# A change to a kernel

A Trainium2 kernel in Tile for eight cores. Each change is traced through the code before it is run; then its result is given, and at the end why.

## The inputs

From the reference program:

~~~python
D_MODEL = 1024
BATCH = 1
SEQ = 128
DEPTH = 2
DEC_BATCH = 1
DEC_SEQ = 256
PAST_LEN = 128
GRID_W = 64
N_HEADS = 8
N_KV_HEADS = 2
HEAD_DIM = 64
ATTN_W = N_HEADS * HEAD_DIM
KV_W = N_KV_HEADS * HEAD_DIM
POOL_WINDOWS = (2, 4, 8, 16)
POOL_GROUPS = len(POOL_WINDOWS)
POOL_GROUP_W = 128
POOL_W = POOL_GROUPS * POOL_GROUP_W
A_IN_W = ATTN_W + 2 * KV_W + POOL_W
MIX_W = ATTN_W + POOL_W
CONV_W = D_MODEL
CONV_K = 3
PEER_HEADS = 8
PEER_NKEYS = 128
PEER_EXPERTS = PEER_NKEYS * PEER_NKEYS
PEER_TOPK = 16
PEER_DK = 128
PEER_BLOCK = 128
Q_BLOCK = 128
ROPE_THETA = 10000.0
N_ATTN_LAYERS = (DEPTH + 1) // 2
N_CONV_LAYERS = DEPTH // 2
EPS = 1e-6
kernel_name = "hybrid_diffusion_attn_pool_conv_peer_step"
_drawn_inputs = setup_float32
def setup_float32(seed: int = 0) -> dict:
    key = jax.random.key(0)
    ks = jax.random.split(key, 24)
    def nrm(k, shape, s):
        return jax.random.normal(k, shape, jnp.float32) * s
    D = D_MODEL
    return {
        "x_prompt": nrm(ks[0], (BATCH, SEQ, D), 1.0),
        "x_sample": nrm(ks[1], (DEC_BATCH, DEC_SEQ, D), 1.0),
        "cache_k": nrm(ks[2], (DEC_BATCH, N_ATTN_LAYERS, PAST_LEN, N_KV_HEADS, HEAD_DIM), 1.0),
        "cache_v": nrm(ks[3], (DEC_BATCH, N_ATTN_LAYERS, PAST_LEN, N_KV_HEADS, HEAD_DIM), 1.0),
        "c": nrm(ks[4], (DEC_BATCH, D), 1.0),
        "c_ctx": nrm(ks[5], (D,), 1.0),
        "mod_w": nrm(ks[6], (DEPTH, D, 6 * D), 0.5 * D ** -0.5),
        "mod_b": nrm(ks[7], (DEPTH, 6 * D), 0.02),
        "norm1_g": 1.0 + nrm(ks[8], (DEPTH, D), 0.02),
        "norm2_g": 1.0 + nrm(ks[9], (DEPTH, D), 0.02),
        "a_in_w": nrm(ks[10], (N_ATTN_LAYERS, D, A_IN_W), D ** -0.5),
        "a_out_w": nrm(ks[11], (N_ATTN_LAYERS, MIX_W, D), MIX_W ** -0.5),
        "q_norm_g": 1.0 + nrm(ks[12], (N_ATTN_LAYERS, HEAD_DIM), 0.02),
        "k_norm_g": 1.0 + nrm(ks[13], (N_ATTN_LAYERS, HEAD_DIM), 0.02),
        "pool_w": nrm(ks[14], (N_ATTN_LAYERS, POOL_GROUPS, POOL_GROUP_W, POOL_GROUP_W), POOL_GROUP_W ** -0.5),
        "pool_scale": 0.5 + nrm(ks[15], (N_ATTN_LAYERS, POOL_W), 0.1),
        "c_in_w": nrm(ks[16], (N_CONV_LAYERS, D, 3 * CONV_W), D ** -0.5),
        "c_conv_w": nrm(ks[17], (N_CONV_LAYERS, CONV_K, CONV_W), CONV_K ** -0.5),
        "c_out_w": nrm(ks[18], (N_CONV_LAYERS, CONV_W, D), CONV_W ** -0.5),
        "peer_wq": nrm(ks[19], (DEPTH, D, PEER_HEADS * 2 * PEER_DK), D ** -0.5),
        "peer_subkeys": nrm(ks[20], (DEPTH, 2, PEER_NKEYS, PEER_DK), PEER_DK ** -0.5),
        "peer_u": nrm(ks[21], (DEPTH, PEER_EXPERTS, D), D ** -0.5),
        "peer_v": nrm(ks[22], (DEPTH, PEER_EXPERTS, D), 0.5),
        "final_g": 1.0 + nrm(ks[23], (D,), 0.02),
    }
def setup_float32(seed=0):
    import zlib
    import numpy as np
    out = dict(_drawn_inputs(seed))
    spreads = {}
    factors = {'cache_k': 3.857,
     'cache_v': 3.38,
     'norm1_g': 2.959,
     'norm2_g': 3.024,
     'q_norm_g': 8.0,
     'k_norm_g': 2.819,
     'final_g': 2.918}
    for name, (base, spread) in spreads.items():
        noise = np.random.default_rng([zlib.crc32(name.encode()), seed]).standard_normal(out[name].shape)
        drawn = base * np.exp(spread * noise) if base else spread * noise
        out[name] = __import__('jax').numpy.asarray(drawn.astype(out[name].dtype))
    for name, factor in factors.items():
        out[name] = (out[name] * factor).astype(out[name].dtype)
    return out
def setup_inputs():
    return {k: jnp.asarray(v).astype(jnp.bfloat16) for k, v in setup_float32(0).items()}
~~~

## The kernel

This version passes the check below. Parts that the changes do not touch are left out, as marked.

~~~python
import numpy as np
from concourse import mybir, bass
from concourse.kernels.custom_comms.mesh import tile_mesh_einops_device
BF = mybir.dt.bfloat16
F32 = mybir.dt.float32
F16 = mybir.dt.float16
I32 = mybir.dt.int32
OP = mybir.AluOpType
AF = mybir.ActivationFunctionType
AX = mybir.AxisListType
SH = ("core_a", "core_b", "hbm")
GROUPS = [list(range(8))]
EPS = 1e-6
# ... lines 14 to 55 left out
    for g, win in enumerate((2, 4, 8, 16)):
# ... lines 57 to 64 left out
def _body(tc, ins, outs):
    nc = tc.nc
    V, S, P, T = nc.vector, nc.scalar, nc.gpsimd, nc.tensor
# ... lines 68 to 70 left out
    NT = (16, 32)
    NA = (128, 256)
    A, B = 0, 1
# ... lines 74 to 83 left out
    with tc.sbuf_pool(name="sb", bufs=1) as sb, \
# ... lines 85 to 87 left out
        def pt(shape, dt, tag, name):
            return ps.tile(shape, dt, tag=tag, name=name, bufs=banks[tag])
        crow = sb.tile([16, 128], BF, name="crow")
        nc.sync.dma_start(out=crow[0:8, :], in_=ins["c_ctx"].rearrange("(k p) -> k p", p=128))
        S.dma_start(out=crow[8:16, :], in_=ins["c"][0].rearrange("(k p) -> k p", p=128))
# ... lines 93 to 102 left out
        m0 = m0p.__enter__()
# ... lines 104 to 109 left out
        def uvt(name):
            return sb.tile([128, 2048], BF, name=name, tag="uv", bufs=16)
# ... lines 112 to 122 left out
        one_a = sb.tile([128, 1], F32, name="one_a")
        V.memset(one_a[:], 0.0)
        warm = sb.tile([128, 1], F32, name="warm")
        S.activation(warm[:], one_a[:], AF.Exp)
        ident = sb.tile([128, 128], BF, name="ident")
        V.memset(ident[:], 0.0)
        P.affine_select(ident[:], ident[:], pattern=[[-1, 128]], compare_op=OP.not_equal, fill=1.0, base=0,
                        channel_multiplier=1)
        identh = sb.tile([128, 128], F16, name="identh")
        V.tensor_copy(identh[:], ident[:])
        ones = sb.tile([128, 128], BF, name="ones")
        V.memset(ones[:], 1.0)
        nrange = sb.tile([128, 1], F32, name="nrange")
        V.memset(nrange[:], -VAL_RANGE / 2)
        def preload(func):
            S.activation(warm[:], one_a[:], func)
        cp_ = pt([128, 16], BF, "tr", "cp_")
        T.transpose(cp_[:], crow[:], ident[0:16, 0:16])
        cvec = sb.tile([128, 16], F32, name="cvec")
        V.tensor_copy(cvec[:], cp_[:])
        sg = sb.tile([128, 16], F32, name="sg")
        S.activation(sg[:], cvec[:], AF.Exp, scale=-1.0)
        V.tensor_scalar(sg[:], sg[:], 1.0, None, OP.add)
        V.reciprocal(sg[:], sg[:])
        sc = sb.tile([128, 8, 2], F16, name="sc")
        V.tensor_tensor(sc[:].rearrange("p k s -> p s k"), cvec[:].rearrange("p (s k) -> p s k", s=2),
                        sg[:].rearrange("p (s k) -> p s k", s=2), OP.mult)
        vp = pt([128, 128], BF, "tr", "vp")
        T.transpose(vp[:], vrow[:], ident[:])
        vec = sb.tile([128, 128], F32, name="vec")
# ... lines 153 to 155 left out
        V.tensor_scalar(vec[:, rows["n1"]:rows["fg"] + 8], vec[:, rows["n1"]:rows["fg"] + 8], 32.0, None, OP.mult)
        def rsq(out, in_, n):
            w = in_.shape[-1]
            v = wk.tile([128, w], F32, name="rsv", tag=f"rsv{w}")
            V.tensor_scalar(v[:], in_, n * EPS, None, OP.add)
            S.activation(v[:], v[:], AF.Sqrt)
            V.reciprocal(out, v[:])
        mods, late = {}, {}
        def modulation(l, modw):
            mp = pt([128, 6, 2], F32, "sc", f"mp{l}")
            for m in range(6):
                for k in range(8):
                    T.matmul(mp[:, m, :], lhsT=modw[m // 2][:, k, (m % 2) * 128:(m % 2) * 128 + 128], rhs=sc[:, k, :],
                             start=(k == 0), stop=(k == 7))
            mine = sb.tile([128, 6, 2], F32, name=f"mine{l}")
            late["mine"] = V.tensor_tensor(mine[:], mp[:],
                            vcol("mod_b", 6 * l, 6 * l + 6).unsqueeze(2).to_broadcast([128, 6, 2]), OP.add)
            ma = sb.tile([128, 8, 12], F32, name=f"ma{l}")
            exch(ma[:], mine[:].rearrange("p m s -> p (m s)"), repeat="R p f -> S p R f")
            return ma
        def modulation_b(l, ma):
            mv = ma[:].rearrange("p r (m s) -> p (r m) s", s=2).rearrange("p (t k) s -> p t k s", k=8)
            sca = sb.tile([128, 2, 8, 2], F32, name=f"sca{l}")
            for n, key in ((0, "n1"), (1, "n2")):
                i = V.scalar_tensor_tensor(sca[:, n], mv[:, 3 * n + 1], 1.0,
                                       vcol(key, 8 * l, 8 * l + 8).unsqueeze(2).to_broadcast([128, 8, 2]),
                                       OP.add, OP.mult)
            mods[l] = (mv, sca)
            return i
        def mvec(l, t, s):
            mv, sca = mods[l]
            src = sca[:, t // 3] if t % 3 == 1 else mv[:, t]
            return src[:, :, s:s + 1].to_broadcast([128, 8, NT[s]])
        preload(AF.Sqrt)
        ss = m0.tile([128, 3], F32, name="ss")
# ... lines 191 to 204 stand in the diff
        rope = m0.tile([128, 2, 2, 64], F32, name="rope")
        nc.sync.dma_start(out=rope[:], in_=rope_c[:])
        ckv = m0.tile([128, 2, 64], BF, name="ckv")
        nc.sync.dma_start(out=ckv[:, 0, :], in_=ins["cache_k"][0, 0, :, 0, :])
        nc.sync.dma_start(out=ckv[:, 1, :], in_=ins["cache_v"][0, 0, :, 0, :])
        band = m0.tile([128, 640], F16, name="band")
        nc.sync.dma_start(out=band[:], in_=band_c[bass.ds(pid // 2, 1)].rearrange("a p f -> (a p) f"))
        poolw = m0.tile([128, 64], BF, name="poolw")
        nc.sync.dma_start(out=poolw[:], in_=ins["pool_w"][0, 0])
        pscb = m0.tile([128, 1], BF, name="pscb")
        nc.sync.dma_start(out=pscb[64:128, :], in_=ins["pool_scale"].rearrange("a p -> p a"))
        xo = m0.tile([48, 1024], BF, name="xo")
        nc.sync.dma_start(out=xo[0:16, :], in_=ins["x_prompt"][0, bass.ds(pid * 16, 16), :])
        nc.sync.dma_start(out=xo[16:48, :], in_=ins["x_sample"][0, bass.ds(pid * 32, 32), :])
        for t in (1, 2, 0):
            junk = m0.tile([128, 1024], BF, name="junk", tag="junk", bufs=2)
# ... lines 221 to 226 stand in the diff
                hp = pt([128, 2, 384], F16, ("tr", "tr", "sc", "g")[k // 2], f"hp{k}")
            hps.append(hp[:, k % 2, :])
        for t in (1, 2, 0):
            for k in range(8):
                T.transpose(hps[k][:, t * 128:t * 128 + 128], xs[:, t, k * 128:k * 128 + 128], identh[:])
        ramp = sb.tile([128, 128, 16], F16, name="ramp")
        P.iota(ramp[:], pattern=[[1, 128], [0, 16]], base=0, channel_multiplier=0,
# ... lines 234 to 239 stand in the diff
        V.tensor_copy(gain[:, 0, :], gp[:, 0:64])
        V.tensor_scalar(gain[:, 1, :], gp[:, 64:128], 8.0, None, OP.mult)
        psc = m0.tile([128, 1], F32, name="psc")
        V.tensor_copy(psc[64:128, :], pscb[64:128, :])
        vh = m0.tile([128, 4, 64], F16, name="vh")
        ckh = m0.tile([128, 64], F16, name="ckh")
        V.tensor_copy(ckh[:], ckv[:, 0, :])
        V.tensor_copy(vh[:, 3, :], ckv[:, 1, :])
        gc = m0.tile([128, 2, 2, 64], F32, name="gc")
        gs = m0.tile([128, 2, 2, 64], F32, name="gs")
        for t in range(2):
            P.tensor_tensor(gc[:, t], gain[:], rope[:, t, 0:1, :].to_broadcast([128, 2, 64]), OP.mult)
            for a in range(2):
                g4 = gain[:, a].rearrange("p (s h f) -> p s h f", s=2, h=2)
                o4 = gs[:, t, a].rearrange("p (s h f) -> p s h f", s=2, h=2)
# ... lines 255 to 272 stand in the diff
                un = sb.tile([128, 2, 1024], BF, name=f"un{l}_{c}", tag="un", bufs=3)
                d = nc.sync.dma_start(out=un[:], in_=ins["peer_u"][l, c * 256:c * 256 + 256].rearrange(
                    "(j p) d -> p j d", p=128))
                if on is not None:
                    gate(d, on)
                uns.append(un)
            def unit(c, j, eng):
                if j == 0:
                    uts.append(uvt(f"ut{l}_{c}")[:].rearrange("p (j k e) -> p j k e", j=2, k=8))
                un, ut = uns[c], uts[c]
                up = pt([128, 8, 128], BF, "tr", "up")
                for k in range(8):
                    T.transpose(up[:, k, :], un[:, j, k * 128:k * 128 + 128], ident[:])
                if eng == "V":
                    V.tensor_copy(ut[:, j], up[:])
                else:
                    S.copy(ut[:, j], up[:])
# ... lines 290 to 293 left out
        def scorew_load(l, on):
# ... lines 295 to 297 left out
            sk = sb.tile([128, 2, 128], BF, name=f"sk{l}", tag="sk")
            nc.sync.dma_start(out=sk[:], in_=ins["peer_subkeys"][l].rearrange("a e d -> e a d"))
            return wq, sk
        def scorew_units(l, wq, sk, eng):
            skT = sb.tile([128, 2, 128], BF, name=f"skT{l}", tag="skT")
            wqT = uvt(f"wqT{l}")[:].rearrange("p (a k e) -> p a k e", a=2, k=8)
            ws = sb.tile([128, 8, 256], F16, name=f"ws{l}", tag="ws")
            def copy(o, i):
                if eng == "V":
                    V.tensor_copy(o, i)
                else:
                    S.copy(o, i)
            def skt():
                skp = pt([128, 2, 128], BF, "tr", "skp")
                for a in range(2):
                    T.transpose(skp[:, a, :], sk[:, a, :], ident[:])
                copy(skT[:], skp[:])
            def wqt(a):
                wp = pt([128, 8, 128], BF, "tr", "wp")
                for k in range(8):
                    T.transpose(wp[:, k, :], wq[:, k, a * 128:a * 128 + 128], ident[:])
                copy(wqT[:, a], wp[:])
            def wsu(k):
                wsp = pt([128, 2, 2, 128], F32, "tr", "wsp")
# ... lines 322 to 324 left out
                copy(ws[:, k:k + 2, :], wsp[:].rearrange("p j a e -> p j (a e)"))
# ... lines 326 to 331 left out
        wq0, sk0 = scorew_load(0, mod0_done)
        sw0, ws0 = scorew_units(0, wq0, sk0, "S")
        wo0 = sb.tile([128, 8, 1024], BF, name="wo0", tag="wo")
        for h in range(2):
            gate(nc.sync.dma_start(out=wo0[64 * h:64 * h + 64],
                                   in_=ins["a_out_w"][0, 512 * h:512 * h + 512].rearrange("(r p) d -> p r d", p=64)),
                 mod0_done)
        uu0, uts0, uload = u_units(0, "S", mod0_done)
        for c in range(3):
            uload(c)
        last = {"i": mod0_done}
# ... lines 343 to 347 left out
            modw1.append(mw)
        for c in range(3):
            load_modw1(c)
        vts0, vts1 = [], []
        for c in range(2):
            load_v(0, c, vts0, mod0_done)
        for_u0 = iter(uu0)
        def fill(it, n=1):
            for _ in range(n):
# ... lines 357 to 384 stand in the diff
        o6 = t2[:].rearrange("p t a (s h f) -> p (t a s) h f", s=2, h=2)
# ... lines 386 to 437 stand in the diff
            S.activation(pr[:, t, 0:n], sps[t][:, 0:n], AF.Exp, bias=mx[:, t:t + 1], accum_out=zs[:, t:t + 1])
        def soft2(t):
# ... lines 440 to 485 stand in the diff
        x = {}
        off = (0, 16)
        def xtile(s, name):
            return sb.tile([128, 8, NT[s]], F32, name=f"x{name}{s}", tag=f"x{s}", bufs=2)
        for s in (B, A):
            x[s] = xtile(s, "0")
            V.tensor_copy(x[s][:], xp_[:, :, off[s]:off[s] + NT[s]])
        def ftile(s, name, dt=F32):
            return wk.tile([128, 8, NT[s]], dt, name=name, tag=f"{name}{s}", bufs=1)
        def gated_add(s, l, t, src, name):
            o = ftile(s, "go")
            V.tensor_tensor(o[:], src, mvec(l, t, s), OP.mult)
            xn = xtile(s, name)
            V.tensor_tensor(xn[:], x[s][:], o[:], OP.add)
            x[s] = xn
        def outproj(s, wo, l):
            yp = pt([128, 8, NT[s]], F32, "sc", f"oy{s}")
            for d in range(8):
                for r in range(8):
                    T.matmul(yp[:, d, :], lhsT=wo[:, r, d * 128:d * 128 + 128], rhs=mixr[s][:, r, :], start=(r == 0),
                             stop=(r == 7))
            gated_add(s, l, 2, yp[:], f"m{l}")
        def norm_a(s, gain_):
            xa = ftile(s, "xa")
            q = ftile(s, "nq", BF)
# ... lines 511 to 523 stand in the diff
            else:
                V.tensor_tensor(xa[:], xa[:], rb, OP.mult)
                V.tensor_tensor(out, xa[:], shift, OP.add)
# ... lines 527 to 535 stand in the diff
        def score_mm(s, ws):
            rt[s] = []
            for t in range(NA[s] // 128):
                sp = pt([128, 256], F32, "sc", "rsp")
                for k in range(8):
                    T.matmul(sp[:], lhsT=hall[s][:, k].rearrange("p r t -> p (r t)")[:, t * 128:t * 128 + 128],
                             rhs=ws[:, k, :], start=(k == 0), stop=(k == 7))
                rt[s].append(sp)
        def topk(s):
            nt = NA[s] // 128
            K16 = wk.tile([128, nt, 16], F32, name="K16", tag=f"K16{s}", bufs=1)
            for t in range(nt):
                sp = rt[s][t]
                se = wk.tile([128, 2, 128], F32, name="se", tag="se")
                V.scalar_tensor_tensor(se[:].rearrange("p a e -> p (a e)").bitcast(I32), sp[:].bitcast(I32), -128,
                                       iota[:], OP.bitwise_and, OP.bitwise_or)
                sv = wk.tile([128, 2, 16], F32, name="sv", tag="sv")
                se2 = wk.tile([128, 2, 128], F32, name="se2", tag="se2")
# ... lines 554 to 559 left out
                ix = wk.tile([128, 2, 16], I32, name="ix", tag="ix")
                V.tensor_scalar(ix[:, 0, :], sv[:, 0, :].bitcast(I32), 127, 7, OP.bitwise_and,
                                OP.logical_shift_left)
                V.tensor_scalar(ix[:, 1, :], sv[:, 1, :].bitcast(I32), 127, None, OP.bitwise_and)
                cd = wk.tile([128, 70], F32, name="cd", tag="cd")
                pay = wk.tile([128, 70], I32, name="pay", tag="pay")
                for src, dst, op in ((sv, cd, OP.add), (ix, pay, OP.bitwise_or)):
# ... lines 567 to 570 left out
                ct = wk.tile([128, 70], F32, name="ct", tag="ct")
                V.tensor_scalar(ct[:], cd[:], cd[:, 0:1], -VAL_RANGE, OP.subtract, OP.max)
                ki = wk.tile([128, 70], I32, name="ki", tag="ki")
                V.tensor_scalar(ki[:], ct[:], VAL_RANGE, VAL_ONE * 2 ** VAL_BITS, OP.add, OP.mult)
                kf = wk.tile([128, 70], F32, name="kf", tag="kf")
                V.scalar_tensor_tensor(kf[:].bitcast(I32), ki[:], -(2 ** VAL_BITS), pay[:], OP.bitwise_and,
                                       OP.bitwise_or)
                kf2 = wk.tile([128, 70], F32, name="kf2", tag="kf2")
# ... lines 579 to 582 left out
        def decode(s):
            nt = NA[s] // 128
            K16 = rt[s]
            ki16 = K16[:].bitcast(I32)
            dec = wk.tile([128, 2, nt, 16], I32, name="dec", tag=f"dec{s}", bufs=1)
            qv = wk.tile([128, nt, 16], I32, name="qv", tag=f"qv{s}", bufs=1)
            V.tensor_scalar(qv[:], ki16, VAL_BITS, None, OP.logical_shift_right)
            e = wk.tile([128, nt, 16], F32, name="e", tag=f"e{s}", bufs=1)
            th = wk.tile([128, nt, 16], F32, name="th", tag=f"th{s}", bufs=1)
            S.activation(th[:], qv[:], AF.Tanh, scale=0.5 / VAL_ONE, bias=nrange[:])
            V.tensor_scalar(dec[:, 0], ki16, 7, 127, OP.logical_shift_right, OP.bitwise_and)
            V.tensor_scalar(dec[:, 1], ki16, 127, None, OP.bitwise_and)
            tt = wk.tile([128, nt, 3, 16], F16, name="tt", tag=f"tt{s}", bufs=1)
            V.tensor_copy(tt[:, :, 0:2, :].rearrange("p t j k -> p j t k"), dec[:])
            V.tensor_scalar(e[:], th[:], -1.0, 1.0, OP.mult, OP.add)
            V.reciprocal(e[:], e[:])
            V.scalar_tensor_tensor(e[:], th[:], 1.0, e[:], OP.add, OP.mult)
            z = wk.tile([128, nt], F32, name="z", tag=f"z{s}", bufs=1)
            V.tensor_reduce(z[:], e[:], AX.X, OP.add)
            V.reciprocal(z[:], z[:])
            V.tensor_tensor(tt[:, :, 2, :], e[:], z[:].unsqueeze(2).to_broadcast([128, nt, 16]), OP.mult)
            rt[s] = tt
        hks = {}
        def hk_exch(s, l):
            nt = NA[s] // 128
            tp = pt([48, NA[s]], F16, "tr", "tp")
            for t in range(nt):
                T.transpose(tp[:, t * 128:t * 128 + 128], rt[s][:, t].rearrange("p j k -> p (j k)"), identh[:])
            ts = wk.tile([48, NA[s]], F16, name="ts", tag=f"ts{s}", bufs=1)
            V.tensor_copy(ts[:], tp[:])
            hks[s] = sb.tile([128, 3, NT[s]], F16, name=f"hk{l}{s}", tag=f"hk{s}")
            exch(hks[s][:], ts[:], s, rearrange="R (j k) (S t) -> S (R k) j t", sizes=dict(k=16))
        oab = {}
        def onehot(s, c):
            oa = pp.tile([128, 128, 16], F16, name="oa", tag="oa", bufs=2)
            ob = pp.tile([128, 128, 16], F16, name="ob", tag="ob", bufs=2)
            def bc(j):
                return hks[s][:, j, c * 16:c * 16 + 16].unsqueeze(1).to_broadcast([128, 128, 16])
            V.tensor_tensor(ob[:], ramp[:], bc(1), OP.is_equal)
            V.tensor_tensor(oa[:], ramp[:], bc(0), OP.is_equal)
            V.tensor_tensor(oa[:], oa[:], bc(2), OP.mult)
            oab[s, c] = (oa, ob)
        gsds = {}
        def gate_mm(s, c, n4):
            if n4 == 0:
                gsds[s, c] = pp.tile([128, 8, 16, 16], F16, name=f"gsd{s}{c}", tag="gsd", bufs=2)
            gv = gsds[s, c][:].rearrange("p s j n -> p n (s j)")
            oa, ob = oab[s, c]
            gp = pt([128, 4, 128], F32, "g", "gp")
            for n in range(4):
                T.matmul(gp[:, n, :], lhsT=ob[:, :, n4 * 4 + n], rhs=oa[:, :, n4 * 4 + n], start=True, stop=True)
            S.copy(gv[:, n4 * 4:n4 * 4 + 4, :], gp[:])
        grs = {}
        def gate_ex(s, c):
            gr = pp.tile([128, 8, 16, 16], F16, name=f"gr{s}{c}", tag="gr", bufs=3)
# ... lines 638 to 641 left out
        def u_step(s, uts):
            acts[s] = pp.tile([128, 16, 8, NT[s]], F16, name=f"act{s}", tag=f"act{s}")
            def step(j):
                up = pt([128, NA[s]], F32, "mm", "upp")
# ... lines 646 to 648 left out
                last["i"] = S.activation(acts[s][:, j].rearrange("p r t -> p (r t)"), up[:], AF.Gelu)
            return step
        def wmul(s, c):
            sl = slice(c * 16, c * 16 + 16)
            for j in range(0, 16, 8):
                a = acts[s][:, j:j + 8, :, sl].rearrange("p j r n -> p r j n")
                V.tensor_tensor(a, a, grs[s, c][:, :, j:j + 8, :], OP.mult)
        yrs = {}
        CD = (4, 2)
        def v_step(s, vts, l):
# ... lines 659 to 661 left out
            def step(d):
                c, i = d // cd, d % cd
                if i == 0:
                    cur["ys"] = sb.tile([128, 8, cd, NT[s]], F16, name=f"ys{s}", tag=f"ys{s}", bufs=2)
                ys = cur["ys"]
                vp = pt([128, NA[s]], F32, "mm", "vpp")
# ... lines 668 to 670 left out
                last["i"] = S.copy(ys[:, :, i, :], vp[:].rearrange("p (s t) -> p s t", s=8))
                if i == cd - 1:
                    yr = sb.tile([128, 8, cd, NT[s]], F16, name=f"yr{s}", tag=f"yr{s}", bufs=8 // cd)
# ... lines 674 to 676 left out
            return step
        def ysum_mm(s, cs):
            if cs[0] == 0:
                yrs[s, "p"] = pt([128, 8, NT[s]], F32, "sc", f"ysum{s}")
            ysum = yrs[s, "p"]
            cd = CD[s]
            for c in cs:
                for r in range(8):
                    T.matmul(ysum[:, cd * c:cd * c + cd, :], lhsT=identh[:], rhs=yrs[s][c][:, r], start=(r == 0),
                             stop=(r == 7))
# ... lines 687 to 700 stand in the diff
        modulation_b(1, ma1)
        nc.sync.dma_start(out=outs[2][0, 0], in_=ko[:])
        nc.sync.dma_start(out=outs[3][0, 0], in_=vo[:])
        m0p.__exit__(None, None, None)
        ppp = tc.sbuf_pool(name="pp", bufs=1, reuse_waits="tile")
        pp = ppp.__enter__()
        cin = sb.tile([128, 8, 3, 128], BF, name="cin")
        wo1 = sb.tile([128, 8, 1024], BF, name="wo1", tag="wo")
        def load_cin(j):
            gate(nc.sync.dma_start(out=cin[:, :, j, :], in_=ins["c_in_w"][0].rearrange("(k p) c -> p k c", p=128)[
                :, :, bass.ds(pid * 128 + j * 1024, 128)]), last["i"])
        def load_wo1(q):
            gate(nc.sync.dma_start(out=wo1[:, 2 * q:2 * q + 2, :], in_=ins["c_out_w"][0].rearrange(
                "(r p) d -> p r d", p=128)[:, 2 * q:2 * q + 2, :]), last["i"])
        def gq(s, c, a, b):
            def f():
                for n4 in range(a, b):
                    gate_mm(s, c, n4)
                if b == 4:
                    gate_ex(s, c)
            return f
        def join(*ds):
            r = {}
            for d in ds:
                for i, f in d.items():
                    r.setdefault(i, []).extend(f)
            return r
        def peer_u(l, uts, ws, vts, units, extra):
            score_mm(B, ws)
            topk(B)
            run(16, u_step(B, uts), join({
                6: [lambda: decode(B)],
                7: [lambda: hk_exch(B, l), lambda: onehot(B, 0), lambda: onehot(B, 1)],
                10: [lambda: score_mm(A, ws), lambda: topk(A)],
                13: [gq(B, 0, 0, 1)], 14: [gq(B, 0, 1, 2)], 15: [gq(B, 0, 2, 4)],
            }, {j: [lambda: fill(units)] for j in range(16)},
# ... lines 737 to 744 stand in the diff
        def load_wq1():
            late["wq"] = scorew_load(1, last["i"])
        uu1, uts1, uload = u_units(1, "S")
        peer_u(0, uts0, ws0, vts0, for_u0, ({12: [lambda: load_cin(0)], 14: [lambda: load_cin(1)]}, {
            0: [lambda: load_cin(2)], 4: [load_wq1],
            8: [lambda: uload(0)], 10: [lambda: uload(1)], 12: [lambda: uload(2)],
        }))
        for_u1 = iter(uu1)
        sw1, ws1 = scorew_units(1, *late["wq"], "V")
        run(8, v_step(B, vts0, 0), join(a_gates(), {
        }, {d: [lambda d=d: load_wo1(d)] for d in range(0, 4)},
            {d: [lambda: fill(for_u1), sw1[d - 2]] for d in range(2, 8)}))
        run(8, v_step(A, vts0, 0), {
            0: [lambda: ysum_mm(B, (0, 1, 2)), sw1[6]],
            1: [lambda: ysum_mm(B, (3,)), lambda: ysum_x(B, 0), lambda: nq.update({B: norm_a_l(B, 1, 0)})],
            3: [lambda: norm_gather(B, 1, 0, *nq[B])],
        })
        cps = {}
        def conv_mm(s):
            cps[s] = []
            for j in (1, 2, 0):
                cp = pt([128, NA[s]], F32, "mm", f"cp{j}")
# ... lines 767 to 770 left out
        def conv_rest(s):
            n = NA[s]
            gcs = pp.tile([128, n], F32, name="gcs", tag=f"gcs{s}")
            S.copy(gcs[:], cps[s][0][:])
            ups = pp.tile([128, n + 2], F32, name="ups", tag=f"ups{s}")
            V.memset(ups[:], 0.0)
            V.tensor_tensor(ups[:, 1:n + 1], gcs[:], cps[s][1][:], OP.mult)
            cy = pp.tile([128, n], F32, name="cy", tag=f"cy{s}")
            V.tensor_scalar(cy[:], ups[:, 0:n], vcol("cw", 0, 1), None, OP.mult)
            V.scalar_tensor_tensor(cy[:], ups[:, 1:n + 1], vcol("cw", 1, 2), cy[:], OP.mult, OP.add)
            V.scalar_tensor_tensor(cy[:], ups[:, 2:n + 2], vcol("cw", 2, 3), cy[:], OP.mult, OP.add)
            mixc = sb.tile([128, 8, NT[s]], F16, name=f"mixc{s}", tag=f"mixs{s}")
            V.tensor_tensor(mixc[:], cps[s][2][:].rearrange("p (r t) -> p r t", r=8),
                            cy[:].rearrange("p (r t) -> p r t", r=8), OP.mult)
            mix_exch(s, mixc)
        conv_mm(B)
        conv_rest(B)
        ysum_mm(A, (0, 1))
        ysum_x(A, 0)
        nq[A] = norm_a_l(A, 1, 0)
        fill(for_u1, 1)
        norm_gather(A, 1, 0, *nq[A])
        fill(for_u1, 2)
        outproj(B, wo1, 1)
        nq[B] = norm_a_l(B, 1, 1)
# ... lines 796 to 808 stand in the diff
            nq[s] = norm_a(s, vcol("fg", 0, 8).unsqueeze(2).to_broadcast([128, 8, NT[s]]))
        def final_b(s):
            fn = ftile(s, "fn", BF)
            norm_b(s, *nq[s], fn[:], None)
            n = NT[s]
            fp = pt([n, 1024], BF, "tr", "fp")
            for k in range(8):
                T.transpose(fp[:, k * 128:k * 128 + 128], fn[:, k, :], ident[:])
            fs = sb.tile([n, 1024], BF, name=f"fs{s}")
            V.tensor_copy(fs[:], fp[:])
            fa = sb.tile([n, 8, 1024], BF, name=f"fa{s}", tag="wo")
            exch(fa[:], fs[:], s, repeat="R p f -> S p R f")
            nc.sync.dma_start(out=outs[s][0].rearrange("(r t) d -> t r d", r=8), in_=fa[:])
        run(8, v_step(A, vts1, 1), {
            0: [lambda: ysum_mm(B, (0, 1, 2))],
            1: [lambda: ysum_mm(B, (3,)), lambda: ysum_x(B, 1), lambda: final_a(B)],
            3: [lambda: final_b(B)],
        })
        ysum_mm(A, (0, 1))
        ysum_x(A, 1)
        final_a(A)
        final_b(A)
        ppp.__exit__(None, None, None)
~~~

## The check

Each version is built for the chip and then run in the instruction-level simulator with its race detector on. The run must end, and the outputs must be finite and agree with the reference within bounds. A version can fail by a data race, a semaphore race, a deadlock, NaN or inf, wrong values, a read of memory that it has not written, or a refusal by the build. The simulator fills memory that was never written with NaN and refuses most reads of bytes that still belong to an earlier tile. Tile gives a tile its slot at its first write; tiles of one tag take their slots in the order in which the code first writes them, while other ready work may be reordered; a deadlock over slots is found when the kernel is built. The race detector takes semaphore waits and drains, with what follows from them, as order. Queue order serves between TensorE's matmuls and transposes, except in the row-tile case below; on another engine it does not order a compute instruction's write after an earlier compute instruction's read, whatever the distance. It also counts as data races, when nothing orders them, two engines on one PSUM bank and 32-partition quadrant, reads included; two matmuls from different row tiles of one tiling mode into one bank and quadrant; and two Pool instructions in which different Q7 cores both read or both write the same 16 partitions, the cores being counted from each operand's start partition. A wait on an engine's compute instruction covers its earlier compute instructions. Most reads of SBUF or PSUM bytes last written under another tensor's name are refused, padding included.

## Change 1, to the kernel above

~~~diff
--- before.py
+++ after.py
@@ -191,14 +191,16 @@
         rst = m0.tile([128, 3], F32, name="rst")
         xs = m0.tile([128, 3, 1024], F16, name="xs")
         ma0 = modulation(0, modw0)
-        win = m0.tile([128, 8, 448], BF, name="win")
+        win = m0.tile([128, 8, 320], BF, name="win")
+        wino = m0.tile([128, 8, 128], BF, name="wino")
         aw = ins["a_in_w"][0].rearrange("(k p) c -> p k c", p=128)
         kv = pid // 4
         for o, cols in ((0, bass.ds(pid * 64, 64)), (64, bass.ds(kv * 64 + 512, 64)),
-                        (128, bass.ds(kv * 64 + 640, 64)), (320, bass.ds(576 - kv * 64, 64)),
-                        (384, bass.ds(704 - kv * 64, 64))):
+                        (128, bass.ds(kv * 64 + 640, 64))):
             gate(nc.sync.dma_start(out=win[:, :, o:o + 64], in_=aw[:, :, cols]), late["mine"])
         nc.sync.dma_start(out=win[:, :, 192:320], in_=aw[:, :, bass.ds(pid // 2 * 128 + 768, 128)])
+        for o, cols in ((0, bass.ds(576 - kv * 64, 64)), (64, bass.ds(704 - kv * 64, 64))):
+            nc.sync.dma_start(out=wino[:, :, o:o + 64], in_=aw[:, :, cols])
         grow = m0.tile([1, 128], BF, name="grow")
         S.dma_start(out=grow[:, 0:64], in_=ins["q_norm_g"][:, :])
         S.dma_start(out=grow[:, 64:128], in_=ins["k_norm_g"][:, :])
@@ -221,6 +223,8 @@
             S.activation(junk[:], xt[:, t, :], AF.Square, accum_out=ss[:, t:t + 1])
             rsq(rst[:, t:t + 1], ss[:, t:t + 1], 1024)
             V.tensor_scalar(xs[:, t, :], xt[:, t, :], rst[:, t:t + 1], None, OP.mult)
+            if t == 1:
+                late["m0"] = modulation_b(0, ma0)
         hps = []
         for k in range(8):
             if k % 2 == 0:
@@ -234,6 +238,23 @@
                allow_small_or_imprecise_dtypes=True)
         iota = sb.tile([128, 256], I32, name="iota")
         P.iota(iota[:], pattern=[[0, 2], [1, 128]], base=0, channel_multiplier=0)
+        hT = sb.tile([128, 8, 384], F16, name="hT", tag="hall1", bufs=1)
+        mod0_done = late["m0"]
+        mv0, sca0 = mods[0]
+        zps = {t: pt([128, 320], F32, "mm", f"zp{t}") for t in (1, 2, 0)}
+        def hmod(eng, k, a, b, s):
+            if eng == "S":
+                S.activation(hT[:, k, a:b], hps[k][:, a:b], AF.Identity, scale=sca0[:, 0, k, s:s + 1],
+                             bias=mv0[:, 0, k, s:s + 1])
+            else:
+                V.tensor_scalar(hT[:, k, a:b], hps[k][:, a:b], sca0[:, 0, k, s:s + 1], mv0[:, 0, k, s:s + 1], OP.mult,
+                                OP.add)
+        for ts in ((1, 2), (0,)):
+            for k in range(8):
+                hmod("SV"[k % 2], k, ts[0] * 128, ts[-1] * 128 + 128, int(ts[0] > 0))
+                for t in ts:
+                    T.matmul(zps[t][:], lhsT=hT[:, k, t * 128:t * 128 + 128], rhs=win[:, k, :],
+                             start=(k == 0), stop=(k == 7))
         gp = pt([128, 128], F32, "mm", "gp")
         T.matmul(gp[:], lhsT=ones[0:1, :], rhs=grow[:], start=True, stop=True)
         gain = m0.tile([128, 2, 64], F32, name="gain")
@@ -255,18 +276,6 @@
                 r4 = rope[:, t, 1].rearrange("p (s h f) -> p s h f", s=2, h=2)
                 for h in range(2):
                     P.tensor_tensor(o4[:, :, h], g4[:, :, 1 - h], r4[:, :, h], OP.mult)
-        hT = sb.tile([128, 8, 384], F16, name="hT", tag="hall1", bufs=1)
-        mod0_done = modulation_b(0, ma0)
-        mv0, sca0 = mods[0]
-        zps = {t: pt([128, 512], F32, "mm", f"zp{t}") for t in (1, 2, 0)}
-        zn = (448, 320, 320)
-        for k in range(8):
-            S.activation(hT[:, k, 128:384], hps[k][:, 128:384], AF.Identity, scale=sca0[:, 0, k, 1:2],
-                         bias=mv0[:, 0, k, 1:2])
-            V.tensor_scalar(hT[:, k, 0:128], hps[k][:, 0:128], sca0[:, 0, k, 0:1], mv0[:, 0, k, 0:1], OP.mult, OP.add)
-            for t in (1, 2, 0):
-                T.matmul(zps[t][:, 0:zn[t]], lhsT=hT[:, k, t * 128:t * 128 + 128], rhs=win[:, k, 0:zn[t]],
-                         start=(k == 0), stop=(k == 7))
         def u_units(l, engs, on=None):
             uts, uns = [], []
             def load(c):
@@ -357,28 +366,27 @@
                 f = next(it, None)
                 if f:
                     f()
-        sqs = m0.tile([128, 7, 64], F32, name="sqs")
-        s7 = m0.tile([128, 7], F32, name="s7")
-        r7 = m0.tile([128, 7], F32, name="r7")
+        sqs = m0.tile([128, 6, 64], F32, name="sqs")
+        s7 = m0.tile([128, 6], F32, name="s7")
+        r7 = m0.tile([128, 6], F32, name="r7")
         qk = m0.tile([128, 3, 2, 64], F32, name="qk")
         qh = m0.tile([128, 3, 2, 64], F16, name="qh")
-        ok = m0.tile([128, 64], F32, name="ok")
-        vo = m0.tile([128, 2, 64], BF, name="vo")
-        ko = m0.tile([128, 2, 64], BF, name="ko")
         ph = m0.tile([128, 3, 128], F16, name="ph")
         t1 = m0.tile([128, 2, 2, 64], F32, name="t1")
         t2 = m0.tile([128, 2, 2, 64], F32, name="t2")
-        for t in (1, 2):
+        for t in (1, 2, 0):
             S.activation(sqs[:, 2 * t:2 * t + 2].rearrange("p a d -> p (a d)"), zps[t][:, 0:128], AF.Square)
-        V.tensor_reduce(s7[:, 2:6], sqs[:, 2:6], AX.X, OP.add)
-        rsq(r7[:, 2:6], s7[:, 2:6], 64)
+        V.tensor_reduce(s7[:], sqs[:], AX.X, OP.add)
+        rsq(r7[:], s7[:], 64)
         def qn(t):
             V.tensor_tensor(qk[:, t], zps[t][:, 0:128].rearrange("p (a d) -> p a d", a=2),
                             r7[:, 2 * t:2 * t + 2].unsqueeze(2).to_broadcast([128, 2, 64]), OP.mult)
         qn(1)
         qn(2)
-        S.activation(sqs[:, 0:2].rearrange("p a d -> p (a d)"), zps[0][:, 0:128], AF.Square)
-        S.activation(sqs[:, 6, :], zps[0][:, 320:384], AF.Square)
+        preload(AF.Exp)
+        for t in (1, 2, 0):
+            S.copy(ph[:, t, :], zps[t][:, 192:320])
+            S.copy(vh[:, t, :], zps[t][:, 128:192])
         V.tensor_tensor(t1[:], qk[:, 1:3], gc[:], OP.mult)
         q6 = qk[:, 1:3].rearrange("p t a (s h f) -> p (t a s) h f", s=2, h=2)
         g6 = gs[:].rearrange("p t a (s h f) -> p (t a s) h f", s=2, h=2)
@@ -386,52 +394,27 @@
         for h in range(2):
             V.tensor_tensor(o6[:, :, h], q6[:, :, 1 - h], g6[:, :, h], OP.mult)
         V.tensor_tensor(qh[:, 1:3], t1[:], t2[:], OP.add)
+        qT = m0.tile([64, 384], F16, name="qT")
+        kT = m0.tile([64, 512], F16, name="kT")
+        qkb = pt([64, 640], F16, "sc", "qkb")
+        T.transpose(qkb[:, 512:640], ckh[:], identh[:])
         for t in (1, 2):
-            S.copy(vh[:, t, :], zps[t][:, 128:192])
-            S.copy(ph[:, t, :], zps[t][:, 192:320])
-        V.tensor_reduce(s7[:, 0:2], sqs[:, 0:2], AX.X, OP.add)
-        V.tensor_reduce(s7[:, 6:7], sqs[:, 6:7], AX.X, OP.add)
-        for a in (0, 6):
-            rsq(r7[:, a:a + (2 if a == 0 else 1)], s7[:, a:a + (2 if a == 0 else 1)], 64)
+            T.transpose(qkb[:, t * 128 - 128:t * 128], qh[:, t, 0, :], identh[:])
+            T.transpose(qkb[:, t * 128 + 128:t * 128 + 256], qh[:, t, 1, :], identh[:])
+        V.tensor_copy(qT[:, 128:384], qkb[:, 0:256])
+        S.copy(kT[:, 128:512], qkb[:, 256:640])
         qn(0)
         V.tensor_tensor(qh[:, 0], qk[:, 0], gain[:], OP.mult)
-        S.copy(vh[:, 0, :], zps[0][:, 128:192])
-        S.copy(ph[:, 0, :], zps[0][:, 192:320])
-        S.copy(ok[:], zps[0][:, 320:384])
-        S.copy(vo[:, 0, :], zps[0][:, 128:192])
-        S.copy(vo[:, 1, :], zps[0][:, 384:448])
-        for f in sw0[0:3]:
-            f()
-        preload(AF.Exp)
-        qT = m0.tile([64, 384], F16, name="qT")
-        kT = m0.tile([64, 512], F16, name="kT")
-        qp = pt([64, 384], F16, "sc", "qp")
-        kp = pt([64, 512], F16, "sc", "kp")
-        T.transpose(kp[:, 384:512], ckh[:], identh[:])
-        for t in (1, 2):
-            T.transpose(qp[:, t * 128:t * 128 + 128], qh[:, t, 0, :], identh[:])
-            T.transpose(kp[:, t * 128:t * 128 + 128], qh[:, t, 1, :], identh[:])
-        for t in (0,):
-            T.transpose(qp[:, t * 128:t * 128 + 128], qh[:, t, 0, :], identh[:])
-            T.transpose(kp[:, t * 128:t * 128 + 128], qh[:, t, 1, :], identh[:])
-        V.tensor_copy(qT[:], qp[:])
-        V.tensor_copy(kT[:], kp[:])
+        qka = pt([64, 256], F16, "sc", "qka")
         mx = m0.tile([128, 3], F32, name="mx")
         zs = m0.tile([128, 3], F32, name="zs")
         pr = m0.tile([128, 3, 384], F16, name="pr")
         pT = m0.tile([128, 896], F16, name="pT")
         sps = {}
-        for t in (1, 2, 0):
+        def scores(t):
             ks, n = (0, 128) if t == 0 else (128, 384)
             sps[t] = sp = pt([128, 512], F32, "mm", "sp")
             T.matmul(sp[:, 0:n], lhsT=qT[:, t * 128:t * 128 + 128], rhs=kT[:, ks:ks + n], start=True, stop=True)
-        dp = pt([128, 384], F32, "g", "dp")
-        T.matmul(dp[:, 0:128], lhsT=ph[:, 0, :], rhs=band[:, 0:128], start=True, stop=True)
-        for kt in range(2):
-            T.matmul(dp[:, 128:384], lhsT=ph[:, 1 + kt, :], rhs=band[:, 128 + kt * 256:384 + kt * 256],
-                     start=(kt == 0), stop=(kt == 1))
-        dT = m0.tile([128, 384], F16, name="dT")
-        S.copy(dT[:], dp[:])
         def soft(t):
             n = 128 if t == 0 else 384
             V.tensor_reduce(mx[:, t:t + 1], sps[t][:, 0:n], AX.X, OP.max, negate=True)
@@ -440,46 +423,57 @@
             n = 128 if t == 0 else 384
             V.reciprocal(zs[:, t:t + 1], zs[:, t:t + 1])
             V.tensor_scalar(pr[:, t, 0:n], pr[:, t, 0:n], zs[:, t:t + 1], None, OP.mult)
+        scores(1)
+        scores(2)
+        for a in range(2):
+            T.transpose(qka[:, a * 128:a * 128 + 128], qh[:, 0, a, :], identh[:])
         soft(1)
         soft(2)
+        V.tensor_copy(qT[:, 0:128], qka[:, 0:128])
+        V.tensor_copy(kT[:, 0:128], qka[:, 128:256])
+        scores(0)
         soft2(1)
         soft(0)
         soft2(2)
-        soft2(0)
+        dp = pt([128, 384], F32, "g", "dp")
+        T.matmul(dp[:, 0:128], lhsT=ph[:, 0, :], rhs=band[:, 0:128], start=True, stop=True)
+        for kt in range(2):
+            T.matmul(dp[:, 128:384], lhsT=ph[:, 1 + kt, :], rhs=band[:, 128 + kt * 256:384 + kt * 256],
+                     start=(kt == 0), stop=(kt == 1))
+        dT = m0.tile([128, 384], F16, name="dT")
+        S.copy(dT[:], dp[:])
+        ptb = pt([128, 3, 256], F16, "sc", "ptb")
+        for t in (1, 2):
+            for kt in range(3):
+                T.transpose(ptb[:, kt, (t - 1) * 128:t * 128], pr[:, t, kt * 128:kt * 128 + 128], identh[:])
+        V.tensor_copy(pT[:, 128:512], ptb[:].rearrange("p a b -> p (a b)")[:, 0:384])
+        S.copy(pT[:, 512:896], ptb[:].rearrange("p a b -> p (a b)")[:, 384:768])
         yp = pt([128, 384], F32, "g", "yp")
         T.matmul(yp[64:128, :], lhsT=poolw[:], rhs=dT[:], start=True, stop=True)
         mixs = {s: sb.tile([128, 8, NT[s]], F16, name=f"mixs{s}", tag=f"mixs{s}") for s in (B, A)}
         S.activation(mixs[B][64:128], yp[64:128, 128:384].rearrange("p (s t) -> p s t", s=8), AF.Copy,
                      scale=psc[64:128, :])
-        S.activation(mixs[A][64:128], yp[64:128, 0:128].rearrange("p (s t) -> p s t", s=8), AF.Copy,
-                     scale=psc[64:128, :])
-        preload(AF.Sqrt)
-        for f in sw0[3:]:
-            f()
-        ptb = pt([128, 3, 256], F16, "sc", "ptb")
-        for t in (1, 2):
-            for kt in range(3):
-                T.transpose(ptb[:, kt, (t - 1) * 128:t * 128], pr[:, t, kt * 128:kt * 128 + 128], identh[:])
-        pta = pt([128, 128], F16, "sc", "pta")
-        T.transpose(pta[:], pr[:, 0, 0:128], identh[:])
-        V.tensor_copy(pT[:, 128:896], ptb[:].rearrange("p a b -> p (a b)"))
-        V.tensor_copy(pT[:, 0:128], pta[:])
+        soft2(0)
         opb = pt([128, 256], F32, "mm", "opb")
         for kt in range(3):
             T.matmul(opb[0:64, :], lhsT=vh[:, 1 + kt, :], rhs=pT[:, 128 + kt * 256:384 + kt * 256],
                      start=(kt == 0), stop=(kt == 2))
-        opa = pt([128, 128], F32, "mm", "opa")
-        T.matmul(opa[0:64, :], lhsT=vh[:, 0, :], rhs=pT[:, 0:128], start=True, stop=True)
         V.tensor_copy(mixs[B][0:64], opb[0:64, :].rearrange("p (s t) -> p s t", s=8))
-        V.tensor_copy(mixs[A][0:64], opa[0:64, :].rearrange("p (s t) -> p s t", s=8))
         mixr = {}
         def mix_exch(s, m):
             mixr[s] = sb.tile([128, 8, NT[s]], F16, name=f"mixr{s}", tag=f"mixr{s}")
             exch(mixr[s][:], m[:], s, rearrange="R p S f -> S p R f")
         mix_exch(B, mixs[B])
+        preload(AF.Sqrt)
+        pta = pt([128, 128], F16, "sc", "pta")
+        T.transpose(pta[:], pr[:, 0, 0:128], identh[:])
+        V.tensor_copy(pT[:, 0:128], pta[:])
+        opa = pt([128, 128], F32, "mm", "opa")
+        T.matmul(opa[0:64, :], lhsT=vh[:, 0, :], rhs=pT[:, 0:128], start=True, stop=True)
+        S.activation(mixs[A][64:128], yp[64:128, 0:128].rearrange("p (s t) -> p s t", s=8), AF.Copy,
+                     scale=psc[64:128, :])
+        V.tensor_copy(mixs[A][0:64], opa[0:64, :].rearrange("p (s t) -> p s t", s=8))
         mix_exch(A, mixs[A])
-        P.tensor_tensor(ko[:, 0, :], qk[:, 0, 1, :], gain[:, 1, :], OP.mult)
-        V.scalar_tensor_tensor(ko[:, 1, :], ok[:], r7[:, 6:7], gain[:, 1, :], OP.mult, OP.mult)
         xp_ = pt([128, 8, 48], BF, "sc", "xp_")
         for k in range(8):
             T.transpose(xp_[:, k, :], xo[:, k * 128:k * 128 + 128], ident[0:48, 0:48])
@@ -511,13 +505,27 @@
             V.tensor_tensor(q[:], x[s][:], x[s][:], OP.mult)
             P.tensor_tensor(xa[:], x[s][:], gain_, OP.mult)
             return xa, q
-        def norm_b(s, xa, q, out, shift):
+        def rsq_newton(out, in_, n, w):
+            v = wk.tile([128, w], F32, name="rnv", tag=f"rnv{w}", bufs=1)
+            y = wk.tile([128, w], F32, name="rny", tag=f"rny{w}", bufs=1)
+            a = wk.tile([128, w], F32, name="rna", tag=f"rna{w}", bufs=1)
+            V.tensor_scalar(v[:], in_, n * EPS, None, OP.add)
+            V.tensor_scalar(y[:].bitcast(I32), v[:].bitcast(I32), 1, None, OP.logical_shift_right)
+            V.tensor_scalar(y[:].bitcast(I32), y[:].bitcast(I32), -1.0, float(0x5f3759df), OP.mult, OP.add)
+            for i in range(3):
+                V.scalar_tensor_tensor(a[:], y[:], -0.5, y[:], OP.mult, OP.mult)
+                V.tensor_tensor(a[:], a[:], v[:], OP.mult)
+                V.scalar_tensor_tensor(out if i == 2 else y[:], a[:], 1.5, y[:], OP.add, OP.mult)
+        def norm_b(s, xa, q, out, shift, newton=False):
             n = NT[s]
             np_ = pt([128, n], F32, "sc", "np_")
             for k in range(8):
                 T.matmul(np_[:], lhsT=ones[:], rhs=q[:, k, :], start=(k == 0), stop=(k == 7))
             r = wk.tile([128, n], F32, name="nr", tag=f"nr{s}")
-            rsq(r[:], np_[:], 1024)
+            if newton:
+                rsq_newton(r[:], np_[:], 1024, n)
+            else:
+                rsq(r[:], np_[:], 1024)
             rb = r[:].unsqueeze(1).to_broadcast([128, 8, n])
             if shift is None:
                 V.tensor_tensor(out, xa[:], rb, OP.mult)
@@ -527,9 +535,9 @@
         hall = {}
         def norm_a_l(s, l, n):
             return norm_a(s, mvec(l, 3 * n + 1, s))
-        def norm_gather(s, l, n, xa, q):
+        def norm_gather(s, l, n, xa, q, newton=False):
             hs = ftile(s, "hs", F16)
-            norm_b(s, xa, q, hs[:], mvec(l, 3 * n, s))
+            norm_b(s, xa, q, hs[:], mvec(l, 3 * n, s), newton)
             hall[s] = sb.tile([128, 8, 8, NT[s]], F16, name=f"hall{l}{n}{s}", tag=f"hall{s}", bufs=1)
             exch(hall[s][:], hs[:], s, repeat="R p k t -> S p k R t")
         rt = {}
@@ -687,14 +695,31 @@
         def ysum_x(s, l):
             gated_add(s, l, 5, yrs[s, "p"][:], f"v{l}")
         nq = {}
-        fill(for_u0, 2)
+        for f in sw0[0:3]:
+            f()
         outproj(B, wo0, 0)
         nq[B] = norm_a_l(B, 0, 1)
         outproj(A, wo0, 0)
         norm_gather(B, 0, 1, *nq[B])
         nq[A] = norm_a_l(A, 0, 1)
-        fill(for_u0, 2)
+        for f in sw0[3:]:
+            f()
         norm_gather(A, 0, 1, *nq[A])
+        ok = m0.tile([128, 64], F32, name="ok")
+        oks = m0.tile([128, 64], F32, name="oks")
+        so = m0.tile([128, 1], F32, name="so")
+        vo = m0.tile([128, 2, 64], BF, name="vo")
+        ko = m0.tile([128, 2, 64], BF, name="ko")
+        zpo = pt([128, 128], F32, "mm", "zpo")
+        for k in range(8):
+            T.matmul(zpo[:], lhsT=hT[:, k, 0:128], rhs=wino[:, k, :], start=(k == 0), stop=(k == 7))
+        S.copy(vo[:, 1, :], zpo[:, 64:128])
+        S.copy(vo[:, 0, :], vh[:, 0, :])
+        S.copy(ok[:], zpo[:, 0:64])
+        S.activation(oks[:], zpo[:, 0:64], AF.Square, accum_out=so[:])
+        P.tensor_tensor(ko[:, 0, :], qk[:, 0, 1, :], gain[:, 1, :], OP.mult)
+        rsq(so[:], so[:], 64)
+        V.scalar_tensor_tensor(ko[:, 1, :], ok[:], so[:], gain[:, 1, :], OP.mult, OP.mult)
         preload(AF.Gelu)
         fill(for_u0, 4)
         ma1 = modulation(1, modw1)
@@ -737,8 +762,9 @@
                 {2 * i: [lambda c=c: load_v(l, c, vts, last["i"])] for i, c in enumerate(range(len(vts) // 2, 8))}, extra[0]))
             run(16, u_step(A, uts), join({
                 0: [gq(B, 1, 0, 1)], 2: [gq(B, 1, 1, 2)], 4: [gq(B, 1, 2, 3)], 6: [gq(B, 1, 3, 4)],
-                7: [lambda: decode(A)],
-                8: [lambda: hk_exch(A, l), lambda: wmul(B, 0), lambda: wmul(B, 1), lambda: onehot(A, 0)],
+                1: [lambda: decode(A)],
+                5: [lambda: hk_exch(A, l), lambda: onehot(A, 0)],
+                7: [lambda: wmul(B, 0), lambda: wmul(B, 1)],
             }, extra[1]))
         def a_gates():
             return {0: [lambda: preload(AF.Sqrt), gq(A, 0, 0, 2)], 1: [gq(A, 0, 2, 4), lambda: wmul(A, 0)]}
@@ -796,13 +822,12 @@
         conv_mm(A)
         norm_gather(B, 1, 1, *nq[B])
         conv_rest(A)
+        preload(AF.Gelu)
         fill(for_u1, 3)
-        outproj(A, wo1, 1)
-        nq[A] = norm_a_l(A, 1, 1)
-        fill(for_u1, 2)
-        norm_gather(A, 1, 1, *nq[A])
-        preload(AF.Gelu)
-        peer_u(1, uts1, ws1, vts1, for_u1, ({}, {}))
+        peer_u(1, uts1, ws1, vts1, for_u1, ({
+            1: [lambda: outproj(A, wo1, 1), lambda: nq.update({A: norm_a_l(A, 1, 1)})],
+            3: [lambda: norm_gather(A, 1, 1, *nq[A], newton=True)],
+        }, {}))
         run(8, v_step(B, vts1, 1), a_gates())
         fss = {}
         def final_a(s):
~~~

### Trace

1. Hunks in order.
   - h1: `win` [128,8,448] becomes `win` [128,8,320] plus `wino` [128,8,128]; the two other-head loads become ungated loads into `wino`.
   - h2: `modulation_b(0, ma0)` runs at `t == 1` into `late["m0"]`.
   - h3/h4: `hT` (tag `hall1`, bufs=1), `zps` (tag `mm`) and the input matmuls move ahead of `gp` (`mm`); S and V alternate over k; zps shrinks to 320 columns.
   - h5/h6/h7: sqs/s7/r7 go from 7 to 6; q/k transposes move to `qkb` and `qka` (`sc`); scores are split; `dp`, `yp`, `ptb`, `pta`, `opb`, `opa` are reordered.
   - h8/h9: `rsq_newton`, flag `newton`.
   - h10: sw0 moves; `zpo` (`mm`) computes the other head from `hT` and `wino`; ok, oks, so, vo, ko are made here; six `fill(for_u0)` disappear.
   - h11: decode, hk_exch, onehot and wmul get new step numbers.
   - h12: A's layer-1 projection, norm and gather move into `peer_u(1)`.

2. h1: who writes every column read? `win` 0:64, 64:128, 128:192 come from three loads and 192:320 from one, so 0:320 is complete. `wino` 0:64 holds a_in_w columns 576-64kv and 64:128 holds 704-64kv, the old columns 320:384 and 384:448. Bytes: 8·448·2 = 7168 before, 5120+2048 after, equal.

3. h2: does a name precede its value? The loop is `for t in (1, 2, 0)`, so `late["m0"]` is set on the first trip, and `mod0_done = late["m0"]` follows the loop. `ma0` comes from `modulation(0, modw0)` in code before it, and `vec` is scaled earlier still.

4. h3 loop. First pass ts=(1,2): k=0 on S writes hT[:,0,128:384], scale index s=1; k=1 on V; k=7 on V. Second pass ts=(0,): columns 0:128, s=0. Each zps tile gets start at k=0 and stop at k=7; 320·4 = 1280 bytes, each tile its own bank. S reading hps[0] and V reading hps[1] touch one bank, since `hp` is [128,2,384]. The tile's bank tracking serialises two engines on one tensor, so no collision follows.

5. Can `gp` block itself? The bank counts are in left-out lines; the old input matmuls write all three `zps` tiles at every k, so at least three exist. Assume exactly three: zps[1], zps[2], zps[0] fill them and gp needs one back. zps[1] is released by its Square, `qn(1)` and the `ph` and `vh` copies. None of these reads `gain`: s7 reduces sqs, r7 comes from s7, qn reads zps and r7. On V, `V.tensor_copy(gain[:, 0, :], gp[:, 0:64])` stands ahead of qn in code, but it is not ready, while qn is, and ready work may be reordered. gp then precedes sp(1), which needs gain through gc and qh; the order zps, gp, sp1, sp2, sp0, opb, opa, zpo contains no wait on a later member.

6. h5: sqs indices 2t:2t+2 for t=1,2,0 fill 2:4, 4:6, 0:2, all before the reduce of six. `rsq` makes a width-6 scratch. vh rows 1, 2, 0 are copied and row 3 comes from the cache.

7. h6 indices: qkb 640·2 = 1280 bytes. t=1: q at 0:128, k at 256:384. t=2: q at 128:256, k at 384:512. Cache k is at 512:640. qT[128:384] takes 0:256 and kT[128:512] takes 256:640, so `ks, n = 128, 384` reads k1, k2, cache, matching vh[1..3]. qka supplies qT[0:128] and kT[0:128], both before `scores(0)`. qT columns 128:384 suffice for scores(1) and (2). Every read has a writer.

8. h7: ptb is [128,3,256] F16, 1536 bytes; flat 0:384 goes to pT 128:512 and 384:768 to 512:896. opb reads 128+256kt, the last being 640:896. pT[0:128] is written from pta before opa. pr[:,1] and pr[:,2] are normalised before ptb, and `soft2(0)` precedes pta. V and S split ptb, again one tensor. mixs[B] rows 64:128 are written by S and 0:64 by V before `mix_exch(B, ...)`; mixs[A] likewise. yp holds its `g` bank until A's activation; dp frees its bank through dT first; the next `g` tile comes in peer_u.

9. h8: the ALU is fp32, by the Trainium skill's Vector page. The shift is a raw-bit operation; `-1.0` mult and the `0x5f3759df` add then run in fp32, rounding integers near 1e9 by some tens of units, harmless in a seed. The first Newton step computes (1.5 - 0.5·v·y²)·y; three steps from a few-percent seed reach fp32 accuracy. The result 1/sqrt(sum+n·EPS) is what `rsq` returns. y is read and rewritten on V only, with Tile's tracked dependencies. np_ is the sole PSUM input of its instruction.

10. h10, the weightiest place. `hT` has tag `hall1` with one buffer, and `hall[s]` uses `tag=f"hall{s}", bufs=1`, which for B=1 is the same slot. In code, `norm_gather(B, 0, 1, ...)` first writes the new hall before `T.matmul(zpo[:], lhsT=hT[:, k, 0:128], ...)` reads hT. Is this a cycle? The hall write waits for hT's last accessor, the eighth zpo matmul. That matmul needs hT, wino (an ungated load) and an `mm` slot. The previous `mm` tiles are sp, opb and opa, freed by softmax work and by the mixs copies, none of which needs hall. So zpo is ready work and may go ahead of the waiting exchange, and the cycle does not close. The tag's first-write order, hT then hall, is respected. The body of `exch` is left out; the printed lines give zpo no dependence on it. Between hT's writes and zpo no other `hall1` tile intervenes.

11. The rest of h10: `so` is accumulated by the Square over zpo 0:64, then becomes 1/sqrt(so+64·EPS); ko[:,1] = ok·so·gain[:,1], and gain[:,1] holds the factor 8 as before. vo[:,0] rounds through F16, a small error. qk[:,0,1] and gain are still live in m0. The DMAs of ko and vo precede `m0p.__exit__`. Pool reads SBUF only.

12. Units: `fill(for_u0, 4)` leaves four in front, and each peer_u step adds one, so before step 15 nineteen have been requested of roughly sixteen; step j trails unit j. Layer 1: 6+1+2+3 = 12 in front. In layer 0 wqT's first write still precedes the first ut in tag `uv`. sw0 finishes before `score_mm(B, ws)`.

13. h11: `decode(A)` at step 1 follows topk(A) at step 10 of the previous run; hk_exch(A) and onehot(A,0) stand at 5. `oa` has two buffers: B0, B1, then A0 takes B0's, whose matmuls ended at steps 13 to 15. gate_ex(B,1) comes from `gq(B, 1, 3, 4)` at 6, and wmul(B,1) at 7 finds its entry. `gr` has three buffers for B0, B1, A0.

14. h12: mixr[A] is set in conv_rest(A) before; outproj(A) at 1, norm_gather(A) at 3, score_mm(A) at 10. The hall0 slot's former readers are conv_mm(A), already written in code. `sc` tiles of topk(B) are released by V without needing A.

15. Weighing: operands, indices and initialisations close. The riskiest access is hT read by zpo after the same-slot hall's first write in code; it closes because `T.matmul(zpo[:], ...)` depends on nothing from that exchange and is free to run first. gp behind zps rests on the same freedom. Should the builder fail to hoist either, a slot deadlock would be the first failure. The forecast is a pass, with that deadlock as the main alternative.

Verdict before the run: it passes the check (chance of passing: 66 in 100).

### Result

The version deadlocked.

~~~text
concourse.bass_interp.DeadlockException: Deadlock detected!
Tile gp_352 (needed by I-353, InstMatmult from kernel.py::259) is waiting for a slot of tag 'mm' of pool 'ps' (bufs=3); all of that tag's slots are held by zp0_311, zp1_309, zp2_310.
Tile un0_3_819 (needed by I-820, InstDMACopy from kernel.py::283) is waiting for a slot of tag 'un' of pool 'sb' (bufs=3); all of that tag's slots are held by un0_0_385, un0_1_387, un0_2_389.
If the tiles on a line above must be live at the same time, raise bufs= for their tag or give some of them another tag.
Core 0, ins I-355, InstTensorCopy from kernel.py::261 deadlocked waiting for instruction I-353, InstMatmult from kernel.py::259 to complete in instruction I-355
Core 0, ins I-356, InstTensorScalarPtr from kernel.py::262 deadlocked waiting for instruction I-353, InstMatmult from kernel.py::259 to complete in instruction I-356
Core 0, ins I-356, InstTensorScalarPtr from kernel.py::262 deadlocked waiting for instruction I-355, InstTensorCopy from kernel.py::261 to start in instruction I-356
Core 0, ins I-358, InstTensorCopy from kernel.py::264 deadlocked waiting for instruction I-356, InstTensorScalarPtr from kernel.py::262 to start in instruction I-358
Core 0, ins I-361, InstTensorCopy from kernel.py::267 deadlocked waiting for instruction I-358, InstTensorCopy from kernel.py::264 to start in instruction I-361
Core 0, ins I-362, InstTensorCopy from kernel.py::268 deadlocked waiting for instruction I-361, InstTensorCopy from kernel.py::267 to start in instruction I-362
Core 0, ins I-365, InstTensorTensor from kernel.py::272 deadlocked waiting for instruction I-355, InstTensorCopy from kernel.py::261 to complete in instruction I-365
Core 0, ins I-365, InstTensorTensor from kernel.py::272 deadlocked waiting for instruction I-356, InstTensorScalarPtr from kernel.py::262 to complete in instruction I-365
[cut]
~~~

## Trying a fix

The message says that gp's matmul (I-353) waits for one of three mm slots, all held by zp1, zp2 and zp0, and that V's gain copy (I-355) waits for I-353, with I-356, I-358 and later V work behind it. The zps are released by `qn`, which stands later on V; its wait is likely in the cut part. The change put the `zps` matmuls before `gp`, which step 5 trusted reordering to cure. un0_3 likely follows, since its slot needs later transposes. The repair lets gp's slot be freed by earlier V work: gp and its gain copies go before the zps, as originally. The same slip: `zpo` reads `hT` only after `norm_gather(B, 0, 1, ...)` writes the next hall1 tile, so its matmuls move ahead of it.

~~~diff
--- before.py
+++ after.py
@@ -239,4 +239,9 @@
         iota = sb.tile([128, 256], I32, name="iota")
         P.iota(iota[:], pattern=[[0, 2], [1, 128]], base=0, channel_multiplier=0)
+        gp = pt([128, 128], F32, "mm", "gp")
+        T.matmul(gp[:], lhsT=ones[0:1, :], rhs=grow[:], start=True, stop=True)
+        gain = m0.tile([128, 2, 64], F32, name="gain")
+        V.tensor_copy(gain[:, 0, :], gp[:, 0:64])
+        V.tensor_scalar(gain[:, 1, :], gp[:, 64:128], 8.0, None, OP.mult)
         hT = sb.tile([128, 8, 384], F16, name="hT", tag="hall1", bufs=1)
         mod0_done = late["m0"]
@@ -256,9 +261,4 @@
                     T.matmul(zps[t][:], lhsT=hT[:, k, t * 128:t * 128 + 128], rhs=win[:, k, :],
                              start=(k == 0), stop=(k == 7))
-        gp = pt([128, 128], F32, "mm", "gp")
-        T.matmul(gp[:], lhsT=ones[0:1, :], rhs=grow[:], start=True, stop=True)
-        gain = m0.tile([128, 2, 64], F32, name="gain")
-        V.tensor_copy(gain[:, 0, :], gp[:, 0:64])
-        V.tensor_scalar(gain[:, 1, :], gp[:, 64:128], 8.0, None, OP.mult)
         psc = m0.tile([128, 1], F32, name="psc")
         V.tensor_copy(psc[64:128, :], pscb[64:128, :])
@@ -696,4 +696,7 @@
             gated_add(s, l, 5, yrs[s, "p"][:], f"v{l}")
         nq = {}
+        zpo = pt([128, 128], F32, "mm", "zpo")
+        for k in range(8):
+            T.matmul(zpo[:], lhsT=hT[:, k, 0:128], rhs=wino[:, k, :], start=(k == 0), stop=(k == 7))
         for f in sw0[0:3]:
             f()
@@ -711,7 +714,4 @@
         vo = m0.tile([128, 2, 64], BF, name="vo")
         ko = m0.tile([128, 2, 64], BF, name="ko")
-        zpo = pt([128, 128], F32, "mm", "zpo")
-        for k in range(8):
-            T.matmul(zpo[:], lhsT=hT[:, k, 0:128], rhs=wino[:, k, :], start=(k == 0), stop=(k == 7))
         S.copy(vo[:, 1, :], zpo[:, 64:128])
         S.copy(vo[:, 0, :], vh[:, 0, :])
~~~

gp now takes the first mm slot and its two gain copies free it for zp0; zp1 and zp2 use the others. The later mm tiles wait only for earlier readers. zpo now ends hT's use before the hall tile of B is written, and holds its slot across no other mm allocation. No tile grows. The remaining risk is a hidden fault in the moved layer-1 work, the integer seed of `rsq_newton`, or the left-out unit loads. Chance of passing: 77 in 100.

The patched version passed the check.

The message names `gp`, and with `gp` and its gain copies moved the check passes; `zpo` was moved in the same patch, so the pass alone does not separate the two moves. The patched version was not run on a chip. In code order the `zps` matmuls on Tensor, and Vector's share of `hmod`, now stand behind work that needs `grow`. Placing `gp` between the two `ts` passes would likely serve too. "The same slip" is unproven for `zpo`: no printed Tensor work before it needs the new tile.

## Why change 1 failed

The deciding rule, from the message and the code, is that, while all slots of a tag are held, the releases must not all sit, through what they need or on an engine that keeps the written order (as the `to start` lines of the message show for Vector), behind instructions that wait, through another tile, for a slot of that tag. Before the change `gp` was written first and its readers preceded the zps readers on Vector, so its slot came back without them.

On a chip. The build stops while the instructions are being ordered, so no program exists and nothing reaches a chip.

The trace in hindsight. Step 5 went wrong. It found four `mm` tiles on an assumed three slots, then closed the question with "it is not ready, while qn is, and ready work may be reordered". That permission was taken as a guarantee that `qn` would pass the waiting gain copies on its own engine; no data dependence on `gain` was taken for no dependence at all.

The printed code showed the risk: the only `gp` readers and every `qn` are Vector instructions, and the readers come first. The old `zps` loop supports at least three slots, and nothing printed showed a fourth.

Step 10 used a similar argument for `hT`, but its case differs. `zpo` is Tensor work and, as far as printed, nothing before it on that engine needs the new `hall1` tile. So the step's conclusion is supported by the code, though its reason was weak; the patched version moved `zpo` as well and so did not test it. Step 15 ranked a slot deadlock second and named `gp` as one possible place, but tied it to a failed hoist and did not follow it through.

Step 1 also miscounts: two `fill(for_u0, 2)` calls disappear, which is four units and not six. Step 12's four in front is right, and the result does not turn on it.

To carry over. When a change moves a group of tiles ahead of another tile of the same tag and fills its slots, and the engines keep the written order, list the engine of each reader that frees a slot, and check that for at least one slot none of them stands, itself or through what it needs, behind a writer or reader of the waiting tile on that engine. Permission to reorder ready work does not hold on an engine whose order is fixed, as Vector's is in the message's `to start` lines.
